# A change to a kernel

A Trainium2 kernel in raw Bass. Each change is traced through the code before it is run; then its result is given, and at the end why.

## The inputs

From the reference program:

~~~python
D_MODEL = 1024
BATCH = 1
SEQ = 2048
DEPTH = 2
CHUNK = 64
MEM_LEN = 256
HEAD_DIM = 64
EPS = 1e-6
A_HEADS = 8
A_KV_HEADS = 2
A_WINDOW = 128
A_WIN_CHUNKS = A_WINDOW // CHUNK
B_HEADS = 8
SB_BLOCK = 128
C_HEADS = 16
C_KV_LATENT = 256
IDX_HEADS = 8
IDX_DIM = 64
C_TOPK_MAX = 256
C_BLOCK = 128
M_HEADS = 4
A_W = A_HEADS * HEAD_DIM
A_KVW = A_KV_HEADS * HEAD_DIM
B_W = B_HEADS * HEAD_DIM
C_W = C_HEADS * HEAD_DIM
M_W = M_HEADS * HEAD_DIM
EVEN_SPLITS = (A_W, A_KVW, A_KVW, A_W, B_W, B_W, B_W, B_W, M_W, M_W)
EVEN_IN = sum(EVEN_SPLITS)
EVEN_OUT = A_W + B_W + M_W
ODD_SPLITS = (C_W, C_KV_LATENT, IDX_HEADS * IDX_DIM, IDX_DIM, IDX_HEADS, C_W, M_W, M_W)
ODD_IN = sum(ODD_SPLITS)
ODD_OUT = C_W + M_W
N_EVEN = (DEPTH + 1) // 2
N_ODD = DEPTH // 2
kernel_name = 'hybrid_swa_stickbreak_dsa_memory_trunk'
_drawn_inputs = setup_inputs
def setup_inputs(seed: int = 0) -> dict:
    key = jax.random.key(seed)
    ks = jax.random.split(key, 20)
    def nrm(k, shape, scale):
        return jax.random.normal(k, shape, jnp.float32) * scale
    return {
        'x': nrm(ks[0], (BATCH, SEQ, D_MODEL), 1.0),
        'mem': nrm(ks[1], (BATCH, MEM_LEN, D_MODEL), 1.0),
        'e_norm': 1.0 + nrm(ks[2], (N_EVEN, D_MODEL), 0.02),
        'e_w_in': nrm(ks[3], (N_EVEN, D_MODEL, EVEN_IN), D_MODEL ** -0.5),
        'e_sinks': nrm(ks[4], (N_EVEN, A_HEADS), 0.5),
        'e_mem_norm': 1.0 + nrm(ks[5], (N_EVEN, D_MODEL), 0.02),
        'e_w_mem_kv': nrm(ks[6], (N_EVEN, D_MODEL, 2 * M_W), D_MODEL ** -0.5),
        'e_w_out': nrm(ks[7], (N_EVEN, EVEN_OUT, D_MODEL), EVEN_OUT ** -0.5),
        'o_norm': 1.0 + nrm(ks[8], (N_ODD, D_MODEL), 0.02),
        'o_w_in': nrm(ks[9], (N_ODD, D_MODEL, ODD_IN), D_MODEL ** -0.5),
        'o_kv_norm': 1.0 + nrm(ks[10], (N_ODD, C_KV_LATENT), 0.02),
        'o_w_uk': nrm(ks[11], (N_ODD, C_KV_LATENT, C_HEADS, HEAD_DIM), C_KV_LATENT ** -0.5),
        'o_w_uv': nrm(ks[12], (N_ODD, C_KV_LATENT, C_HEADS, HEAD_DIM), C_KV_LATENT ** -0.5),
        'o_mem_norm': 1.0 + nrm(ks[13], (N_ODD, D_MODEL), 0.02),
        'o_w_mem_kv': nrm(ks[14], (N_ODD, D_MODEL, 2 * M_W), D_MODEL ** -0.5),
        'o_w_out': nrm(ks[15], (N_ODD, ODD_OUT, D_MODEL), ODD_OUT ** -0.5),
        'final_norm': 1.0 + nrm(ks[16], (D_MODEL,), 0.02),
    }
def setup_inputs(seed=0):
    import zlib
    import numpy as np
    out = dict(_drawn_inputs(seed))
    spreads = {}
    factors = {'e_sinks': 3.945,
     'e_mem_norm': 5.96,
     'o_kv_norm': 8.0,
     'o_mem_norm': 8.0,
     'final_norm': 2.862}
    for name, (base, spread) in spreads.items():
        noise = np.random.default_rng([zlib.crc32(name.encode()), seed]).standard_normal(out[name].shape)
        drawn = base * np.exp(spread * noise) if base else spread * noise
        out[name] = __import__('jax').numpy.asarray(drawn.astype(out[name].dtype))
    for name, factor in factors.items():
        out[name] = (out[name] * factor).astype(out[name].dtype)
    return out
~~~

## The kernel

This version passes the check below. Parts that the changes do not touch are left out, as marked.

~~~python
from contextlib import ExitStack
import concourse.bass as bass
from concourse import mybir
F32 = mybir.dt.float32
BF16 = mybir.dt.bfloat16
F32R = mybir.dt.float32r
I32 = mybir.dt.int32
U32 = mybir.dt.uint32
U8 = mybir.dt.uint8
ALU = mybir.AluOpType
ACT = mybir.ActivationFunctionType
AX_X = mybir.AxisListType.X
P = 128
S = 2048
D = 1024
NT = S // P
HD = 64
# ... lines 18 to 20 left out
LAT = 256
A_HEADS, B_HEADS, C_HEADS, I_HEADS, M_HEADS = 8, 8, 16, 8, 4
# ... lines 23 to 27 left out
BANK = 512
# ... lines 29 to 31 left out
GB = BANK // P
# ... lines 33 to 35 left out
HT = S // 2
# ... lines 37 to 40 left out
class Scope:
# ... lines 42 to 47 left out
        self.taken = []
# ... lines 49 to 64 left out
    def sb(self, name, shape, dt=F32, side=None):
        return self.ctx.enter_context(self.nc.sbuf_tensor(self.tag + name, shape, dt, side=side))
    def ps(self, name, shape, dt=F32):
        return self.ctx.enter_context(self.nc.psum_tensor(self.tag + name, shape, dt))
    def sem(self, name):
        self.taken.append(self.ctx.enter_context(self.nc.semaphore(self.tag + name)))
        return self.taken[-1]
# ... lines 72 to 169 left out
def project(nc, srcT, KT, T, w_fm, nfm, fm_scale, fm_out, tm_jobs, WW=2 * P, beside=None, fetch=(), fetched_from=0):
    gw = min(BANK, T)
    ng = T // gw
    nt = T // P
    TG = 2
# ... lines 175 to 185 left out
        parts = [sc.sb(f"parts{k}", [P, 2, gw], F32R) for k in range(4)]
# ... lines 187 to 189 left out
        rows = [t[:].bitcast(F32) for t in parts]
# ... lines 191 to 361 left out
def project_halves(nc, hT, late_dram, w_fm, nfm, fm_scale, fm_out, jobs_of, beside, between, ramp):
    KT, WW, TG = D // P, 2 * P, 2
    ng, nt = HT // BANK, HT // P
    jobs = [jobs_of(0), jobs_of(1)]
    nj = len(jobs[0])
    per = nfm + nj
# ... lines 368 to 370 left out
        half, n = u // per, u % per
        return half, n, n >= nfm
    def first_event(u):
        half, n, of_rows = unit(u)
# ... lines 375 to 387 left out
        half, n, of_rows = unit(u)
        return sum(piece[2] for piece in jobs[half][n - nfm]) if of_rows else P
    with Scope(nc) as sc:
# ... lines 391 to 393 left out
        parts = [sc.sb(f"parts{k}", [P, 2, BANK], F32R) for k in range(4)]
        ready = sc.sb("ready", [P, 1])
        gate = sc.sb("gate", [P, 1])
        rows = [t[:].bitcast(F32) for t in parts]
# ... lines 398 to 415 left out
        with nc.Block() as block:
            @block.sync
            def _(sp):
# ... lines 419 to 433 left out
                def fetch(t):
                    sp.wait_ge(summed, first_event(per - 1) + t + 1)
                    at = slice(t * P, (t + 1) * P)
# ... lines 437 to 496 left out
            def _(act):
# ... lines 498 to 503 left out
                for e, (u, x) in enumerate(events()):
                    half, n, of_rows = unit(u)
                    if not of_rows:
# ... lines 507 to 516 left out
                        at = half * HT + x * BANK
# ... lines 518 to 544 left out
def latent_products(nc, c, ckv, gain, w_keys, w_values, kc, vc, search, keys):
    KT, CH, NP, NF, NV = LAT // P, 4, NT // 2, 8, 4
    NE = CH * (NF + NV * CH)
    per = NF + NV * CH
    TG, NR = 2, 5
    with Scope(nc) as sc:
# ... lines 551 to 556 left out
        parts = [sc.sb(f"parts{k}", [P, 2, BANK], F32R) for k in range(NR)]
        rows = [sc.sb(f"rows{k}", [P, TG, LAT]) for k in range(4)]
# ... lines 559 to 573 left out
        taken = sc.sem("taken")
# ... lines 575 to 601 left out
        with nc.Block() as block:
            @block.sync
            def _(sp):
# ... lines 605 to 613 left out
                def send_columns(f):
                    at = f // NF * BANK
# ... lines 616 to 723 left out
            def _(dve):
# ... lines 725 to 741 left out
                def low_part(t):
                    dve.wait_ge(hi_made, t + 1)
                    at = at_ring(t)
# ... lines 745 to 782 left out
            def _(pe):
                def turn(t):
                    pe.wait_ge(normed, t + 1)
                    if t >= 4:
                        pe.wait_ge(taken, t - 3)
                    for j in range(KT):
                        last = nc.tensor.transpose(tp[t % 4][:, j * P:(j + 1) * P], cx[:, t, j * P:(j + 1) * P],
                                                   c.ident[:])
                    last.then_inc(turned, 1)
                def products(first, last):
                    for e in range(first, last):
# ... lines 794 to 799 left out
                        if of_keys:
                            at = gr % 2 * BANK
# ... lines 802 to 821 left out
def first_norms(nc, c, x, mem, gains, w_keys, w_values, km, vm, hT):
    KT, MT, NX, R, TPB, MH = D // P, MEM // P, NT, 8, 3, MEM
# ... lines 824 to 826 left out
    with Scope(nc) as sc:
# ... lines 828 to 831 left out
        parts = [sc.sb(f"parts{k}", [P, 2, MH], F32R) for k in range(4)]
# ... lines 833 to 855 left out
        def quarter(k):
            at = slice(HT + k * MH, HT + (k + 1) * MH)
# ... lines 858 to 874 left out
        with nc.Block() as block:
            @block.sync
            def _(sp):
                def rows(q):
# ... lines 879 to 903 left out
                sp.dma_start(g[2][:], gains[2].broadcast_to([P, D])).then_inc(g_in[2], 16)
# ... lines 905 to 934 left out
            def _(act):
# ... lines 936 to 959 left out
                def evacuate(e):
# ... lines 961 to 963 left out
                    if of_keys(e):
                        nc.scalar.copy(parts[e % 4][:, 0, :], acc[e % 2][:, 0:MH])
                        nc.scalar.copy(parts[e % 4][:, 1, :].bitcast(F32), acc[e % 2][:, 0:MH]).then_inc(emptied, 1)
                    else:
                        nc.scalar.copy(parts[e % 4][:, 0, :].bitcast(F32), acc[e % 2][:, 0:MH]).then_inc(emptied, 1)
                    if e >= 1:
                        store(e - 1)
                def hi_part(i):
# ... lines 972 to 974 left out
                    nc.scalar.copy(turned_parts(i)[0], in_bank(i)).then_inc(hi_made, 1)
# ... lines 976 to 993 left out
            def _(dve):
                def mean(q):
                    dve.wait_ge(squared, 2 * q + 2)
                    nc.vector.tensor_scalar(rms[:, 2 * q:2 * q + 2], ss[:, 2 * q:2 * q + 2], 1.0 / D, EPS,
                                            ALU.mult, ALU.add).then_inc(mean_made, 1)
# ... lines 999 to 1007 left out
                for q in range(NP):
                    dve.wait_ge(root_made, q + 1)
                    nc.vector.reciprocal(rstd[:, 2 * q:2 * q + 2], rms[:, 2 * q:2 * q + 2]).then_inc(rstd_made, 1)
# ... lines 1011 to 1023 left out
            def _(pe):
                def turn(i):
                    pe.wait_ge(normed, i + 1)
                    if i >= TPB:
                        pe.wait_ge(evacuated, i - TPB + 1)
                    for j in range(KT):
                        last = nc.tensor.transpose(tp[i % TPB][:, j * P:(j + 1) * P], tile(i)[:, j * P:(j + 1) * P],
                                                   c.ident[:])
                    last.then_inc(turned, 1)
                def product(e):
# ... lines 1034 to 1041 left out
                    rows, cols = (w, m) if of_keys(e) else (m, w)
# ... lines 1043 to 1050 left out
        self.j, self.hh, self.b, self.kbs = j, hh, b, kbs
class Group:
    def __init__(self, ui, u, a, m, first, last):
        self.ui, self.u, self.a, self.m, self.first, self.last = ui, u, a, m, first, last
def shares(n, of_vector):
    who = ["v" if of_vector(k) else "s" for k in range(n)]
    return who, [who[:k + 1].count(who[k]) for k in range(n)], {w: who.count(w) for w in "vs"}
class FirstKeys:
# ... lines 1059 to 1062 left out
        self.keys_in = sc.sem("keys_in")
    def load(self, sp):
        for half in range(2):
            rows = slice(half * HD, half * HD + HD)
# ... lines 1067 to 1073 stand in the diff
    for j in range(pairs):
        for turn, x, b in ((n, x, b) for n, turn in enumerate(TURNS) for x, b in enumerate(turn)):
# ... lines 1076 to 1082 stand in the diff
                    g.part, u.end = n, len(out)
                    out.append(g)
            units += both
    done_at = {g.u.turn: k for k, g in enumerate(out)}
    for u in units:
        u.turn_end = done_at[u.turn]
    return units, out
class PairTiles:
    def __init__(self, nc, sc, q_rows, k_rows, vals, gates, side=None, ones=0):
        self.rows, self.vals, self.gates, self.width = (*q_rows, *k_rows), vals, gates, HD + ones
# ... lines 1093 to 1096 left out
        self.v_in = sc.sem("v_in")
# ... lines 1098 to 1114 left out
    def load_values(self, sp, v, p, arrived):
# ... lines 1116 to 1118 left out
        for hh in range(2):
            x0 = hh * self.width
            sp.dma_start(v[:, :, x0:x0 + HD], token_view(self.vals, p * P + hh * HD, HD)).then_inc(arrived, 16)
# ... lines 1122 to 1127 left out
    def score(self, nc, gs, banks, stop=True):
        for n, (q, k) in enumerate(((0, 2), (1, 2), (0, 3))):
            for g, bank in zip(gs, banks):
                u, half = g.u, slice(g.u.hh * HD, (g.u.hh + 1) * HD)
# ... lines 1132 to 1139 left out
def turn_pair(nc, c, t_ps, probs, gs, turned):
    for i, (t, g) in enumerate(zip(probs, gs)):
        for x in range(g.m):
            for half in range(2):
# ... lines 1144 to 1158 stand in the diff
    units, gs = paired_groups(PAIRS)
    NG, LEAD, EXP_LEAD, R, US, BATCH, TB = len(gs), 16, 6, 16, 32, 4, 8
    PER_PAIR = NG // PAIRS
    assert PER_PAIR % BATCH == 0
    who, nth, _ = shares(NG, lambda k: k % BATCH == 1)
    turns = [[u for u in units if u.turn == n] for n in range(units[-1].turn + 1)]
    ends = [turn[0].turn_end // BATCH for turn in turns]
    freed_at = {part: 1 + max(u.end for u in units[:2 * NT] if u.b == part * GB) for part in (1, 2, 3)}
    made_by = [sum(map(len, turns[:n + 1])) for n in range(len(turns))]
    with Scope(nc) as sc:
        ahead.spare(sc)
# ... lines 1170 to 1176 stand in the diff
        neg_slope = sc.sb("neg_slope", [P, C_HEADS])
        rden = sc.sb("rden", [P, 2, 4])
        ob = [sc.sb(f"ob{k}", [P, 4 * HD]) for k in range(2)]
# ... lines 1180 to 1186 stand in the diff
        first_stored = sc.sem("first_stored")
        last_stored = sc.sem("last_stored")
        scored = sc.sem("scored")
        biased = sc.sem("biased")
        chain = sc.sem("chain")
        max_made = sc.sem("max_made")
        exp_made = sc.sem("exp_made")
        turned = sc.sem("turned")
        taken = {"s": sc.sem("taken_s"), "v": sc.sem("taken_v")}
        fed = sc.sem("fed")
        slopes_set = sc.sem("slopes_set")
        tables_set = sc.sem("tables_set")
        drained = sc.sem("drained")
        out_made = sc.sem("out_made")
        with nc.Block() as block:
            @block.sync
            def _(sp):
                def load_values(p):
                    if p >= 2:
                        sp.wait_ge(fed, (p - 1) * PER_PAIR)
                    ahead.load_values(sp, v[p % 2], p, v_in[p % 2])
                    if p >= 2:
                        sp.wait_ge(y_stored[p % 2], p // 2 * 16)
                    sp.dma_start(gt[p % 2][:], token_view(gc, p * P, P)).then_inc(g_in[p % 2], 16)
                for p in range(PAIRS):
                    if p + 1 < PAIRS:
                        if p:
                            sp.wait_ge(scored, p * PER_PAIR)
                        ahead.load_part(sp, p + 1, 0)
                        load_values(p + 1)
                        for part in (3, 2, 1):
                            sp.wait_ge(scored, p * PER_PAIR + freed_at[part])
                            ahead.load_part(sp, p + 1, part)
                    if p + 1 < PAIRS:
                        sp.wait_ge(out_made, (p + 1) * 2 * NT)
                        sp.dma_start(token_view(y, p * P, P), gt[p % 2][:]).then_inc(y_stored[p % 2], 16)
                tiles.load_weights(sp)
                p = PAIRS - 1
                for r in range(4):
                    own = slice(-r % 4 * GB, (-r % 4 + 1) * GB)
                    sp.wait_ge(out_made, 2 * p * NT + (r + 1) * 2 * GB)
# ... lines 1228 to 1236 left out
            def _(pe):
                seen = set()
                def score(k):
                    pair = gs[k:k + 2]
# ... lines 1241 to 1246 left out
                        pe.wait_ge(biased, k - 2)
                    ahead.score(nc, pair, [s_ps[x % 4] for x in (k, k + 1)]).then_inc(scored, 2)
                def turn(n):
                    pe.wait_ge(exp_made, n + 2)
                    for x in range(max(0, n - 2), n):
                        pe.wait_ge(taken[who[x]], nth[x])
                    turn_pair(nc, c, t_ps, [probs[x % R] for x in (n, n + 1)], gs[n:n + 2], turned)
# ... lines 1254 to 1271 stand in the diff
                    turn(n)
                    if n + LEAD < NG:
                        score(n + LEAD)
# ... lines 1275 to 1289 stand in the diff
                    if k >= NG:
                        return
                    g = gs[k]
                    u, us = g.u, g.ui % US
                    if g.first:
                        act.wait_ge(max_made, g.ui // 2 + 1)
                    e = probs[k % R][:, 0:g.m * P]
                    nc.scalar.activation(e, e, ACT.Exp, bias=nmx[:, us:us + 1], scale=slope[2 * u.j + u.hh]
# ... lines 1298 to 1300 left out
                for n in range(0, NG, BATCH):
# ... lines 1302 to 1309 left out
            def _(pool):
# ... lines 1311 to 1313 left out
                for n, turn in enumerate(turns):
# ... lines 1315 to 1317 left out
                    pool.wait_ge(drained, n + 1)
                    own = gt[p % 2][:, b:b + w, :]
                    nc.gpsimd.tensor_tensor(own, ob[n % 2][:, 0:w * P].rearrange("p (b d) -> p b d", b=w), own,
                                            ALU.mult).then_inc(out_made, len(turn))
            @block.vector
            def _(dve):
                done = [0]
                def link(ins):
                    done[0] += 1
                    ins.then_inc(chain, 1)
                    dve.wait_ge(chain, done[0])
                def bias(k):
# ... lines 1330 to 1342 left out
                    if not g.last or u.hh == 0:
                        return
                    dve.wait_ge(biased, k + 1)
                    both = slice(us - 1, us + 1)
                    m0 = mx[:, both, 0]
                    if u.ng > 1:
                        m0 = top[:, both]
                        link(nc.vector.tensor_reduce(m0, mx[:, both, 0:u.ng], AX_X, ALU.max))
                    if g.ui == 1:
                        dve.wait_ge(slopes_set, 1)
                    if g.ui >= US:
                        dve.wait_ge(exp_made, units[g.ui - US].end + 1)
# ... lines 1355 to 1369 stand in the diff
                        if e == batch:
                            drain(n)
                for t in v:
                    nc.vector.memset(t[:, :, HD:SW], 1.0)
                    ins = nc.vector.memset(t[:, :, SW + HD:2 * SW], 1.0)
                ins.then_inc(tables_set, 1)
# ... lines 1376 to 1385 stand in the diff
                outputs(NG // BATCH - 1)
def stick_breaking(nc, c, fm, vals, gates, y_dram, ahead, tiles):
    PAIRS = B_HEADS // 2
    units, gs = paired_groups(PAIRS)
    NG, LEAD, SCAN_LEAD, R, BATCH, TB = len(gs), 8, 6, 12, 4, 8
# ... lines 1391 to 1397 stand in the diff
    for u in units:
        wide = len(u.kbs) * P
        if at + wide > CAP:
            at = 0
        base.append(at)
        at += wide
    col = [base[g.ui] + g.a * P for g in gs]
    def last_reader(k):
        lo, hi = col[k], col[k] + gs[k].m * P
        old = [n for n in range(k) if gs[n].ui != gs[k].ui and col[n] < hi and lo <= col[n] + gs[n].m * P - gs[n].first]
        return old[-1] if old else None
    with Scope(nc) as sc:
        ahead.spare(sc)
        v = [ahead.v, sc.sb("v1", [P, NT, 2 * HD])]
        gt = [ahead.g, sc.sb("g1", [P, NT, 2 * HD])]
# ... lines 1413 to 1422 stand in the diff
        first_stored = sc.sem("first_stored")
        last_stored = sc.sem("last_stored")
        scored = sc.sem("scored")
        kept = sc.sem("kept")
        ones_set = sc.sem("ones_set")
        scanned = sc.sem("scanned")
        broken = sc.sem("broken")
        turned = sc.sem("turned")
        taken = sc.sem("taken")
        fed = sc.sem("fed")
        out_made = sc.sem("out_made")
        with nc.Block() as block:
            @block.sync
            def _(sp):
                def load_values(p):
                    if p >= 2:
                        sp.wait_ge(fed, (p - 1) * PER_PAIR)
                    sp.dma_start(v[p % 2][:], token_view(vals, p * P, P)).then_inc(v_in[p % 2], 16)
                    if p >= 2:
                        sp.wait_ge(y_stored[p % 2], p // 2 * 16)
                    sp.dma_start(gt[p % 2][:], token_view(gates, p * P, P)).then_inc(g_in[p % 2], 16)
                for p in range(PAIRS):
                    if p + 1 < PAIRS:
                        if p:
                            sp.wait_ge(scored, p * PER_PAIR)
                        ahead.load_part(sp, p + 1, 0)
                        load_values(p + 1)
                        for part in (3, 2, 1):
                            sp.wait_ge(scored, p * PER_PAIR + freed_at[part])
                            ahead.load_part(sp, p + 1, part)
                    if p + 1 < PAIRS:
                        sp.wait_ge(out_made, (p + 1) * 2 * NT)
# ... lines 1455 to 1458 left out
                for r in range(4):
                    own = slice(-r % 4 * GB, (-r % 4 + 1) * GB)
                    sp.wait_ge(out_made, 2 * p * NT + (r + 1) * 2 * GB)
# ... lines 1462 to 1470 left out
            def _(pe):
                seen = set()
                def score(k):
# ... lines 1474 to 1481 left out
                    banks, first, w = [z_ps[x % 4] for x in (k, k + 1)], pair[0].first, pair[0].m * P
                    ins = ahead.score(nc, pair, banks, stop=not first)
                    if first:
                        for x, bank in enumerate(banks):
                            half = slice(HD * x, HD * x + HD)
# ... lines 1487 to 1489 left out
                                                       c.masked[half, :], start=False, stop=(part == 1))
                    ins.then_inc(scored, 2)
                def turn(n):
                    pe.wait_ge(broken, n + 2)
                    if n:
                        pe.wait_ge(taken, n)
                    turn_pair(nc, c, t_ps, [share[x % R] for x in (n, n + 1)], gs[n:n + 2], turned)
# ... lines 1497 to 1510 stand in the diff
                    for a in range(n, n + BATCH, 2):
                        turn(a)
# ... lines 1513 to 1521 stand in the diff
                def keep(k):
                    if k >= NG:
                        return
                    w = gs[k].m * P
                    act.wait_ge(scored, k + 1)
                    nc.scalar.activation(z_ps[k % 4][:, 0:w], z_ps[k % 4][:, 0:w], ACT.Sigmoid, scale=-SCALE
                                         ).then_inc(kept, 1)
                def copy_out(n):
# ... lines 1530 to 1536 stand in the diff
                    for a in range(n, n + BATCH, 2):
                        copy_out(a)
                        copy_out(a + 1)
                        keep(a + LEAD)
                        keep(a + LEAD + 1)
            @block.gpsimd
            def _(pool):
                for k, g in enumerate(gs):
                    w = g.m * P - g.first
                    if k >= R:
                        pool.wait_ge(turned, k - R + 1)
                    if g.first:
# ... lines 1549 to 1553 left out
            def _(dve):
                nc.vector.memset(ones[:], 1.0).then_inc(ones_set, 1)
                dve.wait_ge(ones_set, 1)
                def scan(k):
                    if k >= NG:
                        return
                    g = gs[k]
# ... lines 1561 to 1565 left out
                    if not g.first:
                        dve.wait_ge(scanned, k - 1)
                        start = left[:, col[k] + w:col[k] + w + 1]
                    dve.wait_ge(kept, k + 1)
# ... lines 1570 to 1589 stand in the diff
                    scan(n + SCAN_LEAD)
                    scan(n + SCAN_LEAD + 1)
                    outputs(n // BATCH - 2)
                    scan(n + SCAN_LEAD + 2)
                    scan(n + SCAN_LEAD + 3)
                outputs(NG // BATCH - 2)
                outputs(NG // BATCH - 1)
# ... lines 1597 to 1600 left out
    parts = ((0, 2 * P), (2 * P, 6 * P), (6 * P, 10 * P), (10 * P, S))
# ... lines 1602 to 1605 left out
def short_attention(nc, c, sets, ahead, keys=None):
    HS = 4
    W = 2 * P
    NS, NPT = len(sets), len(HeadSet.parts)
    NQ = NS * NT
    NP = 2 * NQ
    LEAD, R, US = 4, 4, 4
    per = 2 * NT
    with Scope(nc) as sc:
        NB = min(NS, 2)
# ... lines 1616 to 1619 left out
        gt = [sc.sb(f"g{k}", [P, NT, W]) for k in range(NB)]
        probs = [sc.sb(f"probs{k}", [P, BANK]) for k in range(R)]
        pT = [sc.sb(f"pT{k}", [P, BANK]) for k in range(R)]
# ... lines 1623 to 1631 left out
        rden = sc.sb("rden", [P, US, HS])
        ob = [sc.sb(f"ob{k}", [P, W]) for k in range(2)]
        s_ps = [sc.ps(f"s{k}", [P, 2 * BANK]) for k in range(2)]
        t_ps = [sc.ps(f"t{k}", [P, BANK]) for k in range(2)]
        o_ps = [sc.ps(f"o{k}", [P, BANK]) for k in range(2)]
        part_in = [sc.sems(f"part_in{k}_", NPT) for k in range(NS)]
        v_in = [sc.sems(f"v_in{k}_", NPT) for k in range(NS)]
# ... lines 1639 to 1647 left out
        fed = sc.sem("fed")
        out_made = sc.sem("out_made")
# ... lines 1650 to 1654 left out
        with nc.Block() as block:
            @block.sync
            def _(sp):
                def load(si):
# ... lines 1659 to 1661 left out
                    for a, (x0, x1) in enumerate(d.parts):
                        for half in range(2):
                            rows = slice(half * HD, half * HD + HD)
                            for to, rd in ((kh[t], d.k[0]), (kl[t], d.k[1])):
                                if d.window:
                                    sp.dma_start(to[rows, x0:x1].bitcast(F32), rd[:, x0:x1]).then_inc(part_in[si][a], 16)
# ... lines 1668 to 1673 left out
                        if a == 0 and si >= NB:
                            sp.wait_ge(fed, (si - NB + 1) * per)
                            sp.wait_ge(y_stored[si - NB], 32)
                        own = slice(x0 // P, x1 // P)
                        if d.window:
                            sp.dma_start(v[t][:, own.start * HD:own.stop * HD].rearrange("p (b n) -> p b n", n=HD),
                                         d.v[:, own, :]).then_inc(v_in[si][a], 16)
                        elif a == 0:
                            sp.dma_start(v[t][:, 0:2 * W].rearrange("p (b n) -> p b n", b=2), d.v).then_inc(v_in[si][a], 16)
                        sp.dma_start(gt[t][:, own, :], d.gate[:, own, :]).then_inc(g_in[si][a], 16)
                def store(si, a):
                    rows = slice(a * NT // 2, (a + 1) * NT // 2)
                    sp.wait_ge(gated, si * NT + (a + 1) * NT // 2)
                    sp.dma_start(sets[si].y[:, rows, :], gt[si % NB][:, rows, :]).then_inc(y_stored[si], 16)
# ... lines 1688 to 1701 left out
            def _(pe):
                def score(p):
# ... lines 1704 to 1714 left out
                    if p >= LEAD:
                        pe.wait_ge(exp_made, p - LEAD + 1)
# ... lines 1717 to 1731 left out
                def turn(p):
                    n, j, si, b = where(p)
                    m = sets[si].keys(b)[1]
                    pe.wait_ge(exp_made, p + 1)
                    if p >= 2:
                        pe.wait_ge(taken_v if j else taken_s, p // 2)
                    for x in range(2):
                        for k in range(m):
                            at = x * W + k * P
                            last = nc.tensor.transpose(t_ps[j][:, at:at + P], probs[p % R][:, at:at + P], c.ident[:])
                    last.then_inc(turned, 1)
                def feed(p):
                    n, j, si, b = where(p)
                    d, t = sets[si], si % NB
                    kb, m = d.keys(b)
                    pe.wait_ge(taken_v if j else taken_s, p // 2 + 1)
                    if j == 0 and n >= 2:
                        pe.wait_ge(out_made, n - 1)
                    for a, (x0, _) in enumerate(d.parts):
                        if j == 0 and b * P == x0 and (d.window or a == 0):
                            pe.wait_ge(v_in[si][a], 16)
                    for x in range(2):
                        h = 2 * j + x
                        for k in range(m):
                            v0 = (kb + k) * HD if d.window else k * W + h * HD
                            for r in range(0, P, HD):
                                at = x * W + k * P + r
                                last = nc.tensor.matmul(o_ps[n % 2][r:r + HD, h * HD:(h + 1) * HD],
                                                        pT[p % R][:, at:at + HD], v[t][:, v0:v0 + HD],
                                                        start=(k == 0), stop=(k == m - 1), skip_group_check=True)
                    last.then_inc(fed, 1)
# ... lines 1763 to 1815 left out
            def _(dve):
                done = [0]
                def link(ins):
                    done[0] += 1
                    ins.then_inc(chain, 1)
                    dve.wait_ge(chain, done[0])
# ... lines 1822 to 1838 left out
                def output(n):
                    d, us = sets[n // NT], n % US
                    dve.wait_ge(exp_made, 2 * n + 2)
                    total = rsum[:, us, :]
                    if d.window:
                        total = den[:, us, :]
                        link(nc.vector.tensor_tensor(total, rsum[:, us, :], esink[:, us, :], ALU.add))
                    link(nc.vector.reciprocal(rden[:, us, :], total))
                    dve.wait_ge(fed, 2 * n + 2)
                    if n >= 2:
                        dve.wait_ge(gated, n - 1)
                    nc.vector.tensor_tensor(ob[n % 2][:].rearrange("p (x d) -> p x d", x=HS),
                                            o_ps[n % 2][:, 0:W].rearrange("p (x d) -> p x d", x=HS),
                                            rden[:, us, :].unsqueeze(2).broadcast_to([P, HS, HD]), ALU.mult
                                            ).then_inc(out_made, 1)
# ... lines 1854 to 1867 left out
def index_scores(nc, c, fm, scores):
    pieces = [(b, a, m) for b in range(2, NT) for a, m in chunks(b + 1, PB)]
    per_head = len(pieces)
    units = [(h, b, a, m) for h in range(I_HEADS) for b, a, m in pieces]
# ... lines 1872 to 1959 left out
class Search:
    B0 = TOPK // P
    NB = NT - B0
# ... lines 1963 to 1986 left out
    def link(self, dve, ins):
        self.links += 1
        ins.then_inc(self.ch, 1)
        dve.wait_ge(self.ch, self.links)
# ... lines 1991 to 2073 left out
        self.link(dve, v.scalar_tensor_tensor(out=dist[:], in0=dist[:], scalar=-1.0, in1=dist[:],
                                              op0=ALU.mult, op1=ALU.min))
# ... lines 2076 to 2107 left out
        for k, (one, other) in enumerate(pairs):
# ... lines 2109 to 2116 left out
    def __init__(self, nc, sc, y_dram, w_out, side=None):
# ... lines 2118 to 2127 left out
def out_project(nc, c, y_dram, w_out, resid, gain, ahead, h_dst=None, early=None, late_dram=None, out=None):
    KY, KD = YW // P, D // P
    XN = 1 if early else 2
    with Scope(nc) as sc:
# ... lines 2132 to 2144 left out
        t_ps = sc.ps("t", [P, 3 * BANK])
        o_ps = [sc.ps(f"o{k}", [P, D]) for k in range(2)]
# ... lines 2147 to 2173 left out
        with nc.Block() as block:
            @block.sync
            def _(sp):
# ... lines 2177 to 2180 left out
                def store_late(n):
                    if early and n >= NT // 2:
                        sp.wait_ge(x_taken, n + 1)
                        at = slice((n - NT // 2) * P, (n - NT // 2 + 1) * P)
# ... lines 2185 to 2386 left out
    kc, vc = parts("kc", (C_HEADS * HD, S)), dram("vc", (S, C_HEADS * HD))
# ... lines 2388 to 2495 left out
~~~

## The check

Each version is built for the chip and then run in the instruction-level simulator with its race detector on. The run must end, and the outputs must be finite and agree with the reference within bounds. A version can fail by a data race, a semaphore race, a deadlock, NaN or inf, wrong values, a read of memory that it has not written, or a refusal by the build. The simulator fills memory that was never written with NaN and refuses most reads of bytes that still belong to an earlier tile.

## Change 1, to the kernel above

~~~diff
--- before.py
+++ after.py
@@ -1067,7 +1067,7 @@
             for to, rd in ((self.kh, self.k[0]), (self.kl, self.k[1])):
                 sp.dma_start(to[rows, :].bitcast(F32).rearrange("d (x k) -> d x k", x=M_HEADS),
                              rd.rearrange("(x d) k -> d x k", x=M_HEADS)).then_inc(self.keys_in, 16)
-TURNS = [[0, 1], [2, 3], *([b] for b in range(NT - 1, 7, -1)), [7, 6], [5, 4]]
+TURNS = [[0, 1], [2, 3], *([b] for b in range(NT - 1, 11, -1)), [11, 10], [9, 8], [7, 6], [5, 4]]
 BLOCKS = [b for turn in TURNS for b in turn]
 def paired_groups(pairs):
     units, out = [], []
@@ -1076,7 +1076,7 @@
             both = [Unit(j, hh, b, list(range(b + 1))) for hh in range(2)]
             parts = chunks(b + 1, GB)[::-1]
             for u in both:
-                u.ng, u.turn, u.slot = len(parts), j * len(TURNS) + turn, 2 * (b - min(TURNS[turn])) + u.hh
+                u.ng, u.turn, u.slot = len(parts), j * len(TURNS) + turn, b - min(TURNS[turn])
             for n, (a, m) in enumerate(parts):
                 for u in both:
                     g = Group(len(units) + u.hh, u, a, m, n == 0, n == len(parts) - 1)
@@ -1144,15 +1144,20 @@
                 rows, x0 = slice(half * HD, (half + 1) * HD), (i * g.m + x) * HD
                 last = nc.tensor.transpose(t_ps[half][:, x0:x0 + HD], t[rows, x * P:(x + 1) * P], c.ident[rows, rows])
     last.then_inc(turned, 2)
-def feed_group(nc, o_ps, pT, v, g, vc, fed, w=HD):
-    for x in range(g.m):
-        for half in range(2):
-            x0 = (g.u.hh * g.m + x) * HD
-            last = nc.tensor.matmul(o_ps[half * HD:(half + 1) * HD, 0:w], pT[half][:, x0:x0 + HD],
-                                    v[:, g.u.kbs[g.a + x], vc:vc + w],
-                                    start=(g.first and x == 0 and g.u.hh == 0), stop=(g.last and x == g.m - 1),
-                                    skip_group_check=True)
-    last.then_inc(fed, 1)
+def in_order(t, m):
+    return t[:, 0:2 * m * P].rearrange("p (x h q) -> p h x q", h=2, q=HD)
+def feed_pair(nc, o_ps, pT, v, gs, SW, n, fed):
+    m = gs[0].m
+    for phase in range(2):
+        for x in range(m):
+            for g in gs:
+                half = (phase + n + g.u.hh) % 2
+                rows, x0 = slice(half * HD, (half + 1) * HD), (g.u.hh * m + x) * P
+                last = nc.tensor.matmul(o_ps[:, g.u.hh * BANK + g.u.slot * SW:g.u.hh * BANK + (g.u.slot + 1) * SW],
+                                        pT[rows, x0:x0 + P], v[rows, g.u.kbs[g.a + x], g.u.hh * SW:(g.u.hh + 1) * SW],
+                                        start=(g.first and phase == 0 and x == 0),
+                                        stop=(g.last and phase == 1 and x == m - 1), skip_group_check=True)
+    last.then_inc(fed, 2)
 def sparse_attention(nc, c, fm, kc, vc, gc, y, scores, ahead, tiles):
     slope = slopes(C_HEADS)
     PAIRS, SW = C_HEADS // 2, ahead.width
@@ -1170,7 +1175,7 @@
         v = [ahead.v, sc.sb("v1", [P, NT, 2 * SW])]
         gt = [ahead.g, sc.sb("g1", [P, NT, 2 * HD])]
         probs = [sc.sb(f"probs{k}", [P, BANK]) for k in range(R)]
-        pT = [sc.sb(f"pT{k}", [P, BANK]) for k in range(TB)]
+        pT = [sc.sb(f"pT{k}", [P, 2 * BANK]) for k in range(TB // 2)]
         mx = sc.sb("mx", [P, US, 4])
         top = sc.sb("top", [P, US])
         nmx = sc.sb("nmx", [P, US])
@@ -1180,7 +1185,7 @@
         gate = sc.sb("gate", [P, US])
         s_ps = [sc.ps(f"s{k}", [P, BANK]) for k in range(4)]
         t_ps = [sc.ps(f"t{k}", [P, BANK]) for k in range(2)]
-        o_ps = [sc.ps(f"o{k}", [P, BANK]) for k in range(2)]
+        o_ps = sc.ps("o", [P, 2 * BANK])
         v_in = [ahead.v_in, sc.sem("v_in1")]
         g_in = [ahead.g_in, sc.sem("g_in1")]
         y_stored = sc.sems("y_stored", 2)
@@ -1254,18 +1259,15 @@
                 def feed(n):
                     g = gs[n]
                     u, p = g.u, g.u.j
-                    if g.first and u.turn >= 2:
-                        pe.wait_ge(drained, u.turn - 1)
+                    if g.first and u.turn >= 1:
+                        pe.wait_ge(drained, u.turn)
                     if n % (PER_PAIR) == 0:
                         pe.wait_ge(v_in[p % 2], (p // 2 + 1) * 32)
                         if n == 0:
                             pe.wait_ge(tables_set, 1)
-                    if n % 2 == 0:
-                        for x in (n, n + 1):
-                            pe.wait_ge(taken[who[x]], nth[x])
-                    x0 = u.slot * SW
-                    feed_group(nc, o_ps[u.turn % 2][:, x0:x0 + SW], [pT[(n - u.hh + x) % TB] for x in range(2)],
-                               v[p % 2], g, SW * u.hh, fed, SW)
+                    for x in (n, n + 1):
+                        pe.wait_ge(taken[who[x]], nth[x])
+                    feed_pair(nc, o_ps, pT[n % TB // 2], v[p % 2], gs[n:n + 2], SW, n // 2, fed)
                 for k in range(0, LEAD, 2):
                     score(k)
                 for n in range(0, NG, BATCH):
@@ -1275,15 +1277,16 @@
                         score(n + LEAD + 2)
                     turn(n + 2)
                     if n:
-                        for x in range(n - BATCH, n):
+                        for x in range(n - BATCH, n, 2):
                             feed(x)
-                for x in range(NG - BATCH, NG):
+                for x in range(NG - BATCH, NG, 2):
                     feed(x)
             def copy_out(eng, copy, n):
                 if n >= TB:
                     eng.wait_ge(fed, n // 2 * 2 - TB + 2)
                 eng.wait_ge(turned, n // 2 * 2 + 2)
-                copy(pT[n % TB][:, 0:gs[n].m * P], t_ps[n % 2][:, 0:gs[n].m * P]).then_inc(taken[who[n]], 1)
+                copy(in_order(pT[n % TB // 2], gs[n].m)[:, n % 2, :, :],
+                     t_ps[n % 2][:, 0:gs[n].m * P].rearrange("p (x q) -> p x q", q=HD)).then_inc(taken[who[n]], 1)
             @block.scalar
             def _(act):
                 def exponential(k):
@@ -1355,15 +1358,17 @@
                     nc.vector.tensor_tensor(nmx[:, both], m0, neg_slope[:, 2 * u.j:2 * u.j + 2], ALU.mult
                                             ).then_inc(max_made, 1)
                 def drain(n):
-                    w = len(turns[n])
+                    w = len(turns[n]) // 2
                     dve.wait_ge(fed, turns[n][0].turn_end + 1)
-                    heads = o_ps[n % 2][:, 0:w * SW].rearrange("p (u w) -> p u w", w=SW)
+                    heads = o_ps[:].rearrange("p (h c) -> p h c", h=2)[:, :, 0:w * SW].rearrange(
+                        "p h (b w) -> p h b w", w=SW)
+                    shares = rden[:, n % 2, 0:2 * w].rearrange("p (h b) -> p h b", h=2)
                     if n >= 2:
                         dve.wait_ge(out_made, made_by[n - 2])
-                    link(nc.vector.reciprocal(rden[:, n % 2, 0:w], heads[:, :, HD]))
-                    nc.vector.tensor_tensor(ob[n % 2][:, 0:w * HD].rearrange("p (u d) -> p u d", d=HD),
-                                            heads[:, :, 0:HD],
-                                            rden[:, n % 2, 0:w].unsqueeze(2).broadcast_to([P, w, HD]), ALU.mult
+                    link(nc.vector.reciprocal(shares, heads[:, :, :, HD]))
+                    nc.vector.tensor_tensor(ob[n % 2][:, 0:w * P].rearrange("p (b h d) -> p h b d", h=2, d=HD),
+                                            heads[:, :, :, 0:HD],
+                                            shares.unsqueeze(3).broadcast_to([P, 2, w, HD]), ALU.mult
                                             ).then_inc(drained, 1)
                 def outputs(batch):
                     for n, e in enumerate(ends):
@@ -1376,10 +1381,10 @@
                 for k in range(LEAD):
                     bias(k)
                 for n in range(0, NG, BATCH):
+                    outputs(n // BATCH - 2)
                     copy_out(dve, nc.vector.tensor_copy, n + 1)
                     bias(n + LEAD)
                     bias(n + LEAD + 1)
-                    outputs(n // BATCH - 2)
                     bias(n + LEAD + 2)
                     bias(n + LEAD + 3)
                 outputs(NG // BATCH - 2)
@@ -1391,7 +1396,8 @@
     PER_PAIR = NG // PAIRS
     CAP = 4 * S
     assert PER_PAIR % BATCH == 0
-    ends = [u.turn_end // BATCH for u in units]
+    turns = [[u for u in units if u.turn == n] for n in range(units[-1].turn + 1)]
+    ends = [turn[0].turn_end // BATCH for turn in turns]
     freed_at = {part: 1 + max(u.end for u in units[:2 * NT] if u.b == part * GB) for part in (1, 2, 3)}
     made_by = [sum(1 for u in units if u.turn <= n) for n in range(units[-1].turn + 1)]
     base, at = [], 0
@@ -1413,10 +1419,10 @@
         share = [sc.sb(f"share{k}", [P, BANK]) for k in range(R)]
         ones = sc.sb("ones", [P, BANK])
         left = sc.sb("left", [P, CAP])
-        pT = [sc.sb(f"pT{k}", [P, BANK]) for k in range(TB)]
+        pT = [sc.sb(f"pT{k}", [P, 2 * BANK]) for k in range(TB // 2)]
         z_ps = [sc.ps(f"z{k}", [P, BANK]) for k in range(4)]
         t_ps = [sc.ps(f"t{k}", [P, BANK]) for k in range(2)]
-        o_ps = [sc.ps(f"o{k}", [P, BANK]) for k in range(2)]
+        o_ps = sc.ps("o", [P, 2 * BANK])
         v_in = [ahead.v_in, sc.sem("v_in1")]
         g_in = [ahead.g_in, sc.sem("g_in1")]
         y_stored = sc.sems("y_stored", 2)
@@ -1497,14 +1503,12 @@
                 def feed(n):
                     g = gs[n]
                     u, p = g.u, g.u.j
-                    if g.first and u.turn >= 2:
-                        pe.wait_ge(out_made, made_by[u.turn - 2])
+                    if g.first and u.turn >= 1:
+                        pe.wait_ge(out_made, made_by[u.turn - 1])
                     if n % (PER_PAIR) == 0:
                         pe.wait_ge(v_in[p % 2], (p // 2 + 1) * 16)
-                    if n % 2 == 0:
-                        pe.wait_ge(taken, n + 2)
-                    x0 = u.slot * HD
-                    feed_group(nc, o_ps[u.turn % 2][:, x0:x0 + HD], [pT[(n - u.hh + x) % TB] for x in range(2)], v[p % 2], g, HD * u.hh, fed)
+                    pe.wait_ge(taken, n + 2)
+                    feed_pair(nc, o_ps, pT[n % TB // 2], v[p % 2], gs[n:n + 2], HD, n // 2, fed)
                 for k in range(0, LEAD, 2):
                     score(k)
                 for n in range(0, NG, BATCH):
@@ -1513,9 +1517,9 @@
                         if a + LEAD < NG:
                             score(a + LEAD)
                     if n:
-                        for x in range(n - BATCH, n):
+                        for x in range(n - BATCH, n, 2):
                             feed(x)
-                for x in range(NG - BATCH, NG):
+                for x in range(NG - BATCH, NG, 2):
                     feed(x)
             @block.scalar
             def _(act):
@@ -1530,7 +1534,9 @@
                     if n >= TB:
                         act.wait_ge(fed, n // 2 * 2 - TB + 2)
                     act.wait_ge(turned, n // 2 * 2 + 2)
-                    nc.scalar.copy(pT[n % TB][:, 0:gs[n].m * P], t_ps[n % 2][:, 0:gs[n].m * P]).then_inc(taken, 1)
+                    nc.scalar.copy(in_order(pT[n % TB // 2], gs[n].m)[:, n % 2, :, :],
+                                   t_ps[n % 2][:, 0:gs[n].m * P].rearrange("p (x q) -> p x q", q=HD)
+                                   ).then_inc(taken, 1)
                 for k in range(LEAD):
                     keep(k)
                 for n in range(0, NG, BATCH):
@@ -1570,20 +1576,20 @@
                     nc.vector.tensor_tensor_scan(out=left[:, col[k]:col[k] + w][:, ::-1],
                                                  data0=z_ps[k % 4][:, 0:w][:, ::-1], data1=ones[:, 0:w],
                                                  initial=start, op0=ALU.mult, op1=ALU.min).then_inc(scanned, 1)
-                def output(ui):
-                    u = units[ui]
-                    p = u.j
-                    if ui % (2 * NT) == 0:
+                def output(n):
+                    turn = turns[n]
+                    p, b, w = turn[0].j, min(u.b for u in turn), len(turn) // 2
+                    if n % len(TURNS) == 0:
                         dve.wait_ge(g_in[p % 2], (p // 2 + 1) * 16)
-                    dve.wait_ge(fed, u.turn_end + 1)
-                    cc = slice(HD * u.hh, HD * u.hh + HD)
-                    x0 = u.slot * HD
-                    nc.vector.tensor_tensor(gt[p % 2][:, u.b, cc], o_ps[u.turn % 2][:, x0:x0 + HD],
-                                            gt[p % 2][:, u.b, cc], ALU.mult).then_inc(out_made, 1)
+                    dve.wait_ge(fed, turn[0].turn_end + 1)
+                    own = gt[p % 2][:, b:b + w, :].rearrange("p b (h d) -> p h b d", h=2)
+                    heads = o_ps[:].rearrange("p (h c) -> p h c", h=2)[:, :, 0:w * HD].rearrange(
+                        "p h (b d) -> p h b d", d=HD)
+                    nc.vector.tensor_tensor(own, heads, own, ALU.mult).then_inc(out_made, len(turn))
                 def outputs(batch):
-                    for ui, e in enumerate(ends):
+                    for n, e in enumerate(ends):
                         if e == batch:
-                            output(ui)
+                            output(n)
                 for k in range(SCAN_LEAD):
                     scan(k)
                 for n in range(0, NG, BATCH):
~~~

### Trace

1. Hunks in order.
- TURNS: 11/10 and 9/8 become paired turns.
- `u.slot` becomes `b - min(...)`.
- `feed_group` is replaced by `in_order` and `feed_pair`: 64-row matmuls into all 128 output partitions, `fed` +2.
- Sparse `pT`: four [P,1024] tiles in place of eight [P,512]. `o_ps`: one [P,1024] tensor in place of two banks.
- Sparse `feed`: waits `drained >= turn`, called per pair. `copy_out` writes a strided half of `pT`. `drain` has a new layout in `rden`. `outputs` moves ahead of `copy_out` on Vector.
- Stick breaking: the same `pT`, `o_ps`, `feed` and copy changes. `output` runs per turn, `out_made` += `len(turn)`.

2. Group counts per pair. Turn [0,1]: one part per block, two heads, groups 0-3. [2,3]: groups 4-7. 15, 14, 13, 12: four parts each, 8 groups each, 8-39. [11,10]: three parts each, 40-51. [9,8]: 52-63. [7,6]: 64-71. [5,4]: 72-79. PER_PAIR is 80, so the assert on BATCH holds, and every turn now ends on a multiple of 4. Block order is unchanged, so `freed_at` and the final stores still cover the right blocks: r=1 waits for 16 units, which is turns 0 to 5, with blocks 12-15 in `own`.

3. Is the `pT` layout what `feed_pair` reads? The transposes put head i, block x, query half h at `t_ps[h][:, (i*m+x)*64 ...]`. `in_order` maps "p (x h q) -> p h x q", so the copy puts it at column (i*m+x)*128 + h*64. `feed_pair` reads `x0 = (g.u.hh*m + x)*P`, 128 wide: the full query row in order. For m=4 the top is 1024, the tile's width. `n % TB // 2` is (n%8)//2, so groups 8 and 9 go to tile 0. Copy 8 waits `fed >= 8-8+2 = 2`, which pair 0 gives. The tile size total is the same as before.

4. Scalar copies n and Vector copies n+1 write one `pT` tile with no order between them. Are bytes shared? One takes columns 0-63 of every 128, the other 64-127, so they are disjoint. In sparse attention `feed` waits for both through `taken[who[x]], nth[x]`. In stick breaking Scalar makes both, and `taken >= n+2` covers them.

5. Accumulation. Each head owns a bank: `g.u.hh * BANK + slot*SW`. For pair n, phase 0 covers 64 key rows and phase 1 the other 64, `half = (phase+n+hh)%2`; both heads see both halves for each x. `rows` is used for `pT` and `v` alike, so both operands start at partition 0 or 64. Output starts at partition 0 and is 128 wide. Start occurs once per head per block (g.first, phase 0, x 0). In turn [11,10] block 10's start clears bits over the bank, but block 11's parts are all earlier in `out`. The Trainium skill's PSUM page says the bits go and the data stay, so slot 0 survives.

6. Two row tiles may not write one bank at once, as that page warns. Run m=1, n even: head 0 half 0 (bank A), head 1 half 1 (bank B), head 0 half 1 (A), head 1 half 0 (B). The third goes to bank A from the other row tile; it has to queue behind the second, which holds the same row tile and itself began after the first with the same 65 or 64 columns. The fourth is issued behind the third, which queued behind the second, the last writer of B. At the next pair `n // 2` is odd: head 0 starts with half 1, as its last matmul did. So a bank changes row tile only at the phase step, with a matmul of the new tile between. That is orderly by issue and equal lengths; the skill gives no exact bound for the tail. A small residual doubt stays here.

7. Single `o_ps`: may the next turn overwrite before the drain? Turn 1's first feed (n=4) waits `drained >= 1`, raised by the multiply in `drain(0)`, the last reader of turn 0. Turn 9 waits 9. The first feed of the next pair, turn 10, waits 10. In stick breaking turn 1 waits `out_made >= made_by[0] = 4`; `output(0)` adds 4 on completion. Closed by `made_by[u.turn - 1]`.

8. Deadlock, sparse. Turn 0 ends in batch 0. PE at n=8 does `turn(8)`, scores, `turn(10)`, then feeds 4-7, waiting for `drained >= 1`. Vector at n=8 opens with `outputs(0)`, needing `fed >= 4`, which PE gave at n=4 after transposes 4-7. Those need Vector's `copy_out(5)` at n=4, already past. Middle: turn 6 ends at 51 (batch 12), its drain is at n=56 and needs `fed >= 52` from PE at n=52; PE's n=56 feeds of group 52 need it. No cycle. `drain(n)` also waits `made_by[n-2]`, from Pool, which waits only the earlier drain and its gate. At the end, `outputs(NG//BATCH - 2)` then the last cover the remaining batches.

9. Deadlock, stick breaking. Vector at n does scans n+6 and n+7 before `outputs(n//4-2)`. Their `kept` comes from Scalar's n-4 trip, whose copies need PE transposes up to n-1 and `fed >= n-8`, both from earlier PE trips. Of Vector's work, PE's feeds at n wait only on that output. Scans n+8, n+9 come after it and depend on transposes that precede the feeds. No cycle in the printed lines; part of `scan` is left out but does not change.

10. Drain shapes, w=2: `heads` is [P,2,2,65], strides 512, 65, 1; the ones column at HD gives [P,2,2]. `shares` is rden's four columns, within [P,2,4]. `ob` takes 256 columns, its width, written "(b h d)"; Pool reads it as "p (b d)" with b=w beside `gt[:, b:b+w, :]`, the same order. The operands have three free dims, matching the three 3-D patterns the skill names for `tensor_tensor`. Only one input lies in PSUM in each case. The reciprocal is linked before its reader. The local name `shares` hides the function only inside `drain`.

11. Stick `output`: for w=2 `own` is [P,2,2,64] over gate blocks b and b+1, heads in column halves; `heads` has strides 512, 64, 1, slot = b - min. It reads and writes the same elements in place. `n % len(TURNS)` is 0 at turn 0 of each pair, so the `g_in` wait is kept. `len(turn)` sums to 32 per pair, as the stores expect.

12. Remaining: `fed` rises by 2, and every wait on it is even (turn_end+1, n//2*2-6, multiples of 80). PSUM is 4+2+2 banks, unchanged. The `v_in` and `tables_set` waits are kept at n a multiple of 80 and n=0.

13. Weighing: nothing printed fails. The riskiest new access is the single `o_ps` reused every turn, closed by `pe.wait_ge(drained, u.turn)` and `made_by[u.turn - 1]`; next is the row-tile change within a bank, spaced by the alternating `half`. The forecast is a pass.

Verdict before the run: it passes the check (chance of passing: 88 in 100).

### Result

The version failed with a data race.

~~~text
PsumBankConflict: PSUM bank conflict (core 0): PE WRITE(s10_o) and the earlier PE WRITE(s10_o) both use PSUM bank 6, partitions 0-31, and nothing orders them: the earlier instruction is PE instruction #5401 and engine PE is only synchronized with PE instructions through #5372. PSUM collision: two Tensor Engine matmuls from different row tiles (stationary operands at SBUF partitions 0 and 64, tiling mode 64x128) write the same PSUM bank quadrant (partitions 0-127 and 0-127) without ordering. The PE array runs different row tiles of one tiling mode concurrently; on trn2 this is NRT error 1004 (PSUM_COLLISION) at 4 or more fp32 columns per matmul and silently wrong sums at 1-2 columns.
Prior Instruction I-7907 :  PE Matmult wait:S[s10_taken]>=2 out=[dt.float32@s10_o_set:[[1024, 128], [1, 64]]] in=[dt.float32@s7_v_set:[[2048, 64], [1, 64]], dt.float32@s10_pT0_set:[[1024, 64], [1, 128]]] start_tensor_calc=True stop_tensor_calc=False tile_size=(64, 128) tile_position=(0, 0) 
Current Instruction I-7909 :  PE Matmult out=[dt.float32@s10_o_set:[[1024, 128], [1, 64]]] in=[dt.float32@s7_v_set+131072:[[2048, 64], [1, 64]], dt.float32@s10_pT0_set+65536:[[1024, 64], [1, 128]]] start_tensor_calc=False stop_tensor_calc=True tile_size=(64, 128) tile_position=(64, 0) 
~~~

## Trying a fix

Step 6 already found this fault and left it as a residual doubt. I-7907 and I-7909 are its first and third matmuls: head 0, `m=1`, key rows 0 and 64, both into bank 6. PE is ordered only through #5372, short of #5401, so a completion wait must stand between the phases.

~~~diff
--- before.py
+++ after.py
@@ -1147,7 +1147,9 @@
 def in_order(t, m):
     return t[:, 0:2 * m * P].rearrange("p (x h q) -> p h x q", h=2, q=HD)
-def feed_pair(nc, o_ps, pT, v, gs, SW, n, fed):
+def feed_pair(nc, pe, o_ps, pT, v, gs, SW, n, fed):
     m = gs[0].m
     for phase in range(2):
+        if phase:
+            pe.wait_ge(fed, 2 * n + 1)
         for x in range(m):
             for g in gs:
@@ -1158,5 +1160,5 @@
                                         start=(g.first and phase == 0 and x == 0),
                                         stop=(g.last and phase == 1 and x == m - 1), skip_group_check=True)
-    last.then_inc(fed, 2)
+        last.then_inc(fed, 1)
 def sparse_attention(nc, c, fm, kc, vc, gc, y, scores, ahead, tiles):
     slope = slopes(C_HEADS)
@@ -1268,5 +1270,5 @@
                     for x in (n, n + 1):
                         pe.wait_ge(taken[who[x]], nth[x])
-                    feed_pair(nc, o_ps, pT[n % TB // 2], v[p % 2], gs[n:n + 2], SW, n // 2, fed)
+                    feed_pair(nc, pe, o_ps, pT[n % TB // 2], v[p % 2], gs[n:n + 2], SW, n // 2, fed)
                 for k in range(0, LEAD, 2):
                     score(k)
@@ -1509,5 +1511,5 @@
                         pe.wait_ge(v_in[p % 2], (p // 2 + 1) * 16)
                     pe.wait_ge(taken, n + 2)
-                    feed_pair(nc, o_ps, pT[n % TB // 2], v[p % 2], gs[n:n + 2], HD, n // 2, fed)
+                    feed_pair(nc, pe, o_ps, pT[n % TB // 2], v[p % 2], gs[n:n + 2], HD, n // 2, fed)
                 for k in range(0, LEAD, 2):
                     score(k)
~~~

Each phase now ends with one increment of `fed`, and phase 1 waits for `2 * n + 1`, which covers every earlier write of either bank. Across pairs the alternating `half` keeps each bank's row tile. A whole pair still adds 2, so the even waits elsewhere keep their meaning, and the new wait needs only matmuls already issued, so it cannot deadlock. The remaining risk is a second fault in the new layouts or slot order, hidden until now. Chance of passing: 88 in 100.

The patched version passed the check.

The pass confirms that the wait between the phases orders the row tiles in both attentions, which share `feed_pair`; the patched version was not run on a chip. This cures the fault. It gives up the overlap of one pair's phase 0 with its phase 1, at one wait per pair, and keeps the 64-row matmuls and the bank per head. No printed line needs the same mend.

## Why change 1 failed

The Trainium skill's PSUM page leaves it to software to synchronise different row tiles that write one bank. Before the change `feed_group` contracted all 128 rows through `pT[half][:, x0:x0 + HD]`, so its matmuls had no row tiles to keep apart. That page reports an error or wrong sums for unsynchronised row tiles; whether this spacing, with the other bank's matmul between, does harm on a chip is unclear.

The trace in hindsight. Step 6 went wrong. It found the pair, cited the warning, and closed it with "orderly by issue and equal lengths". That assumed that queueing behind a neighbour in the same row tile orders the bank's two writers. Its summary "with a matmul of the new tile between" is also false for head 1: between its half 1 and its half 0 in bank B stands head 0's half 1, which is the old tile.

The skill's TensorE page says that matmuls of different row tiles overlap, starting about 4 ns apart. Their in-order start and end bound no gap between one's last write and the next one's first. `turn_pair` shows a form that needs no such wait: row half and bank change together, as `t_ps[half]`. Step 13 then ranked the row-tile change below an access that the waits had already closed, and its "nothing printed fails" is false.

Step 5 also has a slip: in the turn [11, 10], block 11 sits in slot 1, so slot 1 is what survives block 10's start. Its conclusion stands: the patched version keeps those starts and passes.

To carry over. When matmuls from different row tiles of one tiling mode write the same quadrant of one PSUM bank, whether or not they add to the same sums, look for a completion wait or an explicit drain between the last write from one row tile and the first from the other; a matmul to another bank between them is no ordering.
